# A change to a kernel

A Trainium2 kernel in raw Bass. Each change is traced through the code before it is run; then its result is given, and at the end why.

## The inputs

From the reference program:

~~~python
D_MODEL = 1024
BATCH = 1
SEQ = 256
DEPTH = 1
N_HEADS = 8
HEAD_DIM = 64
N_KV = 2
GQA = N_HEADS // N_KV
CMP_BLOCK = 32
CMP_STRIDE = 16
SLC_BLOCK = 64
N_SLC = 16
WINDOW = 512
Q_BLOCK = 128
SLC_Q_BLOCK = 64
FORCE_SCORE = 1e4
SCALE = 1.0 / math.sqrt(HEAD_DIM)
CONV_WIDTH = D_MODEL
CONV_K = 3
D_FF = 4 * D_MODEL
EPS = 1e-6
NEG_INF = -1e30
QW = N_HEADS * HEAD_DIM
KVW = N_KV * HEAD_DIM
SPLITS = (QW, KVW, KVW, KVW, KVW, KVW, KVW, 3 * N_HEADS,
          CONV_WIDTH, CONV_WIDTH, CONV_WIDTH, D_MODEL, D_MODEL)
PROJ_WIDTH = sum(SPLITS)
SPLIT_POINTS = tuple(int(v) for v in np.cumsum(SPLITS)[:-1])
N_MEM = 256
CONV_CH = D_MODEL
CONV_WIDTH_2 = 31
HEAD_DIM_2 = D_MODEL // N_HEADS
ATTN_W = N_HEADS * HEAD_DIM_2
IDX_HEADS = 8
IDX_DIM = 64
TOPK_MAX = 256
X_HEADS = 4
X_HEAD_DIM = 128
X_W = X_HEADS * X_HEAD_DIM
D_FF_2 = 4 * D_MODEL
IN_SIZES = (CONV_CH, CONV_CH, ATTN_W, ATTN_W, ATTN_W, IDX_HEADS * IDX_DIM, IDX_DIM, IDX_HEADS, D_MODEL, D_MODEL)
def setup_inputs(seed=0):
    out = dict(first_inputs(seed))
    for name, value in second_inputs(seed + 1).items():
        if name != "x":
            out[name + "_2"] = value
    return out
def setup_inputs(seed=0):
    import zlib
    import numpy as np
    out = dict(_drawn_inputs(seed))
    spreads = {}
    factors = {'q_norm_g': 3.203,
     'k_norm_g': 3.974,
     'cmp_pos_k': 8.0,
     'norm_mix_g_2': 5.628,
     'b_gate_2': 8.0,
     'conv_b_2': 6.58,
     'conv_ln_g_2': 8.0,
     'conv_ln_b_2': 8.0,
     'norm_x_g_2': 8.0,
     'norm_mem_g_2': 8.0,
     'norm_ffn_g_2': 11.317,
     'norm_final_g_2': 8.061}
    for name, (base, spread) in spreads.items():
        noise = np.random.default_rng([zlib.crc32(name.encode()), seed]).standard_normal(out[name].shape)
        drawn = base * np.exp(spread * noise) if base else spread * noise
        out[name] = __import__('jax').numpy.asarray(drawn.astype(out[name].dtype))
    for name, factor in factors.items():
        out[name] = (out[name] * factor).astype(out[name].dtype)
    return out
~~~

## The kernel

This version passes the check below. Parts that the changes do not touch are left out, as marked.

~~~python
import itertools
from contextlib import ExitStack
import numpy as np
import concourse.bass as bass
from concourse import mybir
F32 = mybir.dt.float32
F32R = mybir.dt.float32r
ALU = mybir.AluOpType
ACT = mybir.ActivationFunctionType
AX = mybir.AxisListType
P = 128
D = 1024
# ... lines 13 to 28 left out
N_X, N_MEM, N_2, N_MIX, N_XA, N_FFN, N_END = range(7)
T_X, T_M1, T_MEM, T_2, T_MIX, T_M2, T_XA, T_FFN = range(8)
POW = {n: i for i, n in enumerate((N_X, N_MEM, N_MIX, N_XA, N_END))}
END_PARTS = (((1, 1, 0, 512), (1, 2, 512, 1024)), ((0, 1, 0, 320), (1, 3, 640, 1024), (0, 2, 320, 640)))
TURN = {s: i for i, s in enumerate((T_M1, T_2, T_MIX, T_M2, T_XA, T_FFN))}
GAIN = {T_X: "norm1", T_MEM: "normmem", T_2: "norm2", T_MIX: "normmix", T_XA: "normx", T_FFN: "normffn"}
PE_CONV = 5
HALVES = ("b1_c0", "mk", "b2_cg0", "b2_ca0")
def build(nc, A, out):
    ctx = ExitStack()
    with ctx:
        def sb(name, cols, dt=F32):
            return ctx.enter_context(nc.sbuf_tensor(name, [P, cols], dt))
        def sem(name):
            return ctx.enter_context(nc.semaphore(name))
# ... lines 44 to 46 left out
        XT = sb("XT", 8 * 512, F32R)
        ZO = sb("ZO", 16 * 512, F32R)
        ZT, OT = ZO[:, 0:8 * 512], ZO[:, 8 * 512:16 * 512]
        X = sb("X", 2 * D)
# ... lines 51 to 54 left out
        PB = [ctx.enter_context(nc.psum_tensor(f"pb{i}", [P, 512], F32)) for i in range(8)]
# ... lines 56 to 65 left out
        KXT = work(0, "KXT", 1024)[:, :].rearrange("p (h n) -> p h n", h=4)
# ... lines 67 to 112 left out
        QX = work(W0, "QX", 1024)[:, :].rearrange("p (h n) -> p h n", h=4)
        S5 = work(W0 + 1024, "S5", 2048)[:, :].rearrange("p (i n) -> p i n", i=4)
        P5 = work(W0 + 6144, "P5", 2048)[:, :].rearrange("p (i n) -> p i n", i=4)
# ... lines 116 to 124 left out
        st_end = [0]
        def st(n):
            st_end[0] += n
            assert st_end[0] <= 800
            return ST[:, st_end[0] - n:st_end[0]]
        NS = [{(t, i): st(1) for t in range(2) for i in range(2)} for _ in range(7)]
# ... lines 131 to 137 stand in the diff
        ggv = GG.rearrange("p (t b h) -> p t b h", t=2, b=3)
        CM, CSUM, CRI, CGI = st(16), st(16), st(16), st(16)
        KSS, KSA, KRS = st(1)[0:30, :], st(1)[0:30, :], st(1)[0:30, :]
        IM, INM, ISM, IRI, IGI = ([st(2) for _ in range(4)] for _ in range(5))
        M8 = [[st(8), st(8)] for _ in range(2)]
        WI = st(16)
        units = []
        first, count, kind = {}, {}, {}
        order = []
        def group(name, how, w, n0, n=512, kts=8, kt0=0):
            first[name], count[name], kind[name] = len(units), kts // 2, how
            order.append(name)
            for k in range(0, kts, 2):
                a = w[(kt0 + k) * P:(kt0 + k + 2) * P, n0:n0 + n].rearrange("(k p) n -> p k n", p=P)
                units.append(([(a, 0, n)], 2, n))
        w_in, w_in2 = A["w_in"], A["w_in_2"]
        group("b1_q", "rows", w_in, 0)
        group("b1_kv", "rows", w_in, 512)
# ... lines 156 to 176 left out
        group("mv", "rows", A["wx_kv_2"], 512)
        def conv_groups(i):
            group(f"b2_cg{i}", "cols", w_in2, 1024 + 512 * i)
            group(f"b2_ca{i}", "cols", w_in2, 512 * i)
        conv_groups(0)
        group("b2_qi", "cols", w_in2, 5120)
        ki = w_in2[:, 5632:5696].rearrange("(k p) n -> p k n", p=P)
        wi = w_in2[:, 5696:5704].rearrange("(k p) n -> p k n", p=P)
        first["b2_ki"], count["b2_ki"], kind["b2_ki"] = len(units), 1, "one"
        order.append("b2_ki")
        units.append(([(ki, 0, 64), (wi, 64, 8)], 8, 72))
        conv_groups(1)
        for nm, o in (("k", 3072), ("q", 2048)):
            for i in range(2):
                group(f"b2_{nm}{i}", "cols", w_in2, o + 512 * i)
        for nm, o in (("v", 4096), ("gc", 5704), ("ga", 6728)):
            for i in range(2):
                group(f"b2_{nm}{i}", "rows", w_in2, o + 512 * i)
# ... lines 195 to 205 stand in the diff
        NU = len(units)
        raw_in = [sem(f"raw_landed{i}") for i in range(NRAW)]
        landed, n_raw = [], [0] * NRAW
        for u, (parts, _, _) in enumerate(units):
            n_raw[u % NRAW] += 16 * len(parts)
            landed.append(n_raw[u % NRAW])
        hi, lo = sem("w_hi_made"), sem("w_lo_made")
        unit_done, tile_done = sem("unit_done"), sem("tile_done")
        out_a, out_d = sem("tile_out_act"), sem("tile_out_dve")
        by_act = {"b1_q", "b1_kv", "b1_w", "b1_c1", "b1_gb0", "b1_gb1", "b1_ga0", "b1_ga1", "mv", "b2_cg1", "b2_qi", "b2_ki", "b2_k0", "b2_k1", "b2_q0", "b2_q1", "b2_v0", "b2_v1"}
        tile_at, out_at, bank_of, bank_free = {}, {}, {}, {}
        n_tile, n_out, begin, left = 0, {"a": 0, "d": 0}, 0, [None] * 4
        for name in order:
            end = (unit_done, first[name] + count[name])
            n = {"rows": 2, "cols": 4, "one": 1, "down": 2 if "_dn7" in name else 0}[kind[name]]
# ... lines 221 to 232 stand in the diff
                    bank_of[name, t] = 4 + 2 * int(name[-1]) + t
                    continue
                b = (begin + t) % 4
                bank_of[name, t], bank_free[name, t], left[b] = b, left[b], out_at[name, t]
            begin += n if kind[name] in ("rows", "one") else 0
        x_in, mem_in = [sem("x_landed0"), sem("x_landed1")], [sem("mem_landed0"), sem("mem_landed1")]
        xt_in = [sem(f"x_columns_landed{i}") for i in range(4)]
        mt_in, kx_scaled = sem("mem_columns_landed"), sem("cross_keys_scaled")
        dr_made, rx_done, rx_out = sem("factor_diagonals"), sem("factor_rows"), sem("factor_rows_copied")
        cst_in, prm_in, cb_in, wc_in = sem("consts_landed"), sem("params_landed"), sem("consts2_landed"), sem("wcmp_landed")
        left_out, halves_in, gs_made = sem("left_halves_copied"), sem("halves_multiplied"), sem("conv_gates_made")
        zeros = sem("zeros_made")
        first_in, first_k = [sem(f"first_k_tile_landed{u}") for u in range(3)], [sem(f"first_k_tile_made{u}") for u in range(3)]
        bg_in, gf_in, stored = sem("gate_bias_landed"), sem("final_gain_landed"), sem("stored")
        end_tile, end_x, end_g, end_upper = sem("end_tile"), sem("end_x"), sem("end_gained"), sem("end_upper_columns_added")
# ... lines 248 to 253 stand in the diff
        for s in range(8):
            for j in range(4):
                t_at[s, j] = t_at.get((s, j - 1) if j else (s - 1, 3), 0) + (2 if s in GAIN else 1)
        def t_ready(s):
            def ready(kt):
                if s in GAIN:
                    return t_lo, t_at[s, kt // 2] - 1 + kt % 2
                return t_lo, t_at[s, kt // 2]
            return ready
        dve_step, act_step = sem("dve_step"), sem("act_step")
        q_sq, q_mean, q_rs, q_scaled, g_exp, g_made = (sem(x) for x in (
            "q_squares", "q_mean", "q_factor", "q_scaled", "gate_exp", "gate_made"))
        qk_t, qk_out, k_twice = sem("qk_turned"), sem("qk_copied"), sem("keys_twice")
        kcv_out, kct_zero, kp_made, comp, kc_out, kc_mean, kc_rs, kc_scaled, kc_t, kct_out = (sem(x) for x in (
            "kcv_copied", "kct_zeroed", "kp_made", "compressed", "kc_copied", "kc_mean", "kc_factor", "kc_scaled", "kc_turned", "kct_copied"))
        cs_done, cs_sub, cs_exp, cs_p, pc_t, pc_out = (sem(x) for x in (
            "cmp_scores", "cmp_less_max", "cmp_exp", "cmp_p", "cmp_p_turned", "cmp_p_copied"))
        sc_done, sc_max, sc_exp, sc_ri, sc_p, pt_done, pt_out, pv_done = (sem(x) for x in (
            "scores", "scores_max", "scores_exp", "scores_factor", "scores_p", "p_turned", "p_copied", "pv_summed"))
        sc_biased = sem("scores_biased")
        pair_done, o_hi, o_lo = sem("pair_summed"), sem("o_hi_made"), sem("o_lo_made")
        z_hi, z_lo = sem("z_hi_made"), sem("z_lo_made")
        gate, mixed = sem("gates_made"), sem("mixed")
        right, h_sq, h_hi, h_lo = sem("right_half_copied"), sem("h_squared"), sem("h_hi_made"), sem("h_lo_made")
        ix_done, ix_relu, ix_sum, sel_made = sem("index_scores"), sem("index_relu"), sem("index_summed"), sem("selection")
        wi_t, wi_out, ki_moved = sem("wi_turned"), sem("wi_copied"), sem("ki_moved")
        wq_made, u4_zero, cv_done, y_made, cv_out = (sem(x) for x in (
            "conv_blocks_made", "u4_zeroed", "conv_tile_done", "y_made", "conv_copied"))
        u4_in = sem("u4_landed")
        ln_tiles, ln_sum, ln_mu, ln_sub, ln_sq, ln_sqs, ln_var, ln_sd, ln_norm, silu_done = (sem(x) for x in (
            "ln_tiles_summed", "ln_summed", "ln_mean", "ln_less_mean", "ln_square", "ln_squares_summed", "ln_var", "ln_sd",
            "ln_normed", "silu_done"))
        xs_done, xs_neg, xs_exp, xs_p, xp_t, xp_out, xv_done = (sem(x) for x in (
# ... lines 287 to 298 left out
        def sync_program(e):
            xv = A["x"].rearrange("o (t p) d -> p (o t) d", p=P)
            memv = A["mem_2"].rearrange("o (t p) d -> p (o t) d", p=P)
            def load(u):
                parts, nk, n = units[u]
                view = raw[u % NRAW][:, 0:nk * n].rearrange("p (k n) -> p k n", k=nk)
                for src, c0, w in parts:
                    e.dma_start(view[:, :, c0:c0 + w], src).then_inc(raw_in[u % NRAW], 16)
            def load_columns(i):
                a, b = ((0, 264), (264, 520), (520, 1032), (1032, 2056))[i]
                e.dma_start(XG[:, a:b], A[f"xt{i}"]).then_inc(xt_in[i], 16)
            def load_k(u, k):
                e.dma_start(raw[u][:, 512 * k:512 * k + 512], A["w_first"][2 * u + k]).then_inc(raw_in[u] if k else first_in[u], 16)
# ... lines 312 to 323 left out
            for u in range(NRAW, NU):
                if u in (6, 7):
                    t = u - 6
                    e.dma_start(X[:, t * D:t * D + D], xv[:, t, :]).then_inc(x_in[t], 16)
                if u == 8:
                    e.dma_start(CST[:, :], A["consts"]).then_inc(cst_in, 16)
                if u == 9:
                    e.dma_start(PR[:, 8:NPRM], A["params"][:, 8:NPRM]).then_inc(prm_in, 16)
                if u == 13:
                    e.dma_start(WC, A["wcmp"].rearrange("p (w j e) -> p w j e", w=2, j=16)).then_inc(wc_in, 16)
                if u == 16:
                    e.dma_start(CB[:, :], A["consts2"]).then_inc(cb_in, 16)
                if u == b1 + 46:
                    e.wait_ge(pv_done, 16)
                    e.dma_start(MT[:, :], A["memt"]).then_inc(mt_in, 16)
# ... lines 339 to 354 left out
                if u == f2 + 24:
                    e.wait_ge(xv_done, 4)
                    e.dma_start(GF[:, :], A["norm_final_g_2"].broadcast_to([P, D])).then_inc(gf_in, 16)
# ... lines 358 to 366 left out
        def tensor_program(e):
            def mm(o, l, r, start, stop):
                return e.matmul(o, l, r, start=start, stop=stop, skip_group_check=True)
            def turn(o, s):
                n = s.shape[0]
                return e.transpose(o, s, ident[0:n, 0:n])
            def weights(u):
                e.wait_ge(lo, u + 1)
                return weight_tiles(u)
            def weight_tiles(u):
                _, nk, n = units[u]
                return (whi[u % NW][:, 0:nk * n].rearrange("p (k n) -> p k n", k=nk),
                        wlo[u % NW][:, 0:nk * n].rearrange("p (k n) -> p k n", k=nk))
            def wait_bank(name, t):
                if bank_free[name, t]:
                    e.wait_ge(*bank_free[name, t])
            def first_rows(name, T):
                for u in range(count[name] - 1):
                    h, l = weight_tiles(u)
                    for k in range(2):
                        kt = 2 * u + k
                        e.wait_ge(*((hi, u + 1) if k else (first_k[u], 1)))
                        for part in range(2):
                            e.wait_ge((t_hi, t_lo)[part], kt + 1)
# ... lines 391 to 399 left out
                    i.then_inc(unit_done, 1)
            def rows(name, T, ready, *sides, begin=0):
                last = count[name] - 1
                for q in range(begin, count[name]):
# ... lines 404 to 406 left out
                    for t, k in ([(t, k) for t in range(2) for k in range(2)] if q == last else
# ... lines 408 to 418 left out
                        if k == 1 and t == 1:
                            i.then_inc(unit_done, 1)
                        elif q == last and k == 1:
                            i.then_inc(tile_done, 1)
                    for s in sides:
                        next(s, None)
            def cols_pair(name, T, ready, *sides):
                last = count[name] - 1
                for q in range(count[name]):
# ... lines 428 to 445 left out
                    for f in range(4):
                        if by_tile:
                            long_products(f)
                        for k in range(2):
                            kt = 2 * q + k
                            i = mm(PB[bank_of[name, f]][:, 0:256], l[:, k, f * P:f * P + P],
                                   T[:, kt * 512:kt * 512 + 256], False, q == last and k == 1)
                        if f == 3:
                            i.then_inc(unit_done, 1)
                        elif q == last:
                            i.then_inc(tile_done, 1)
                    for s in sides:
# ... lines 458 to 464 stand in the diff
                        o = PB[bank_of[name, f]][:, 0:256]
                        if q == 0:
                            wait_bank(name, f)
                        for k in range(2):
                            kt = 2 * q + k
                            if f == 0:
                                e.wait_ge(*ready(kt))
                            a = kt * 512
                            mm(o, h[:, k, f * P:f * P + P], T[:, a:a + 256], kt == 0, False)
                            mm(o, h[:, k, f * P:f * P + P], T[:, a + 256:a + 512], False, False)
                            i = mm(o, l[:, k, f * P:f * P + P], T[:, a:a + 256], False, q == last and k == 1)
                        if f == 3:
                            i.then_inc(unit_done, 1)
                        elif q == last:
                            i.then_inc(tile_done, 1)
                    for s in sides:
                        next(s, None)
            def turn_tiles(s, j, src, free=None):
                if free:
                    e.wait_ge(*free)
                for k in range(2):
                    for t in range(2):
                        c = t * D + (2 * j + k) * P
                        i = turn(PB[4 + j][:, k * 256 + t * P:k * 256 + t * P + P], src[:, c:c + P])
                i.then_inc(turned, 1)
            def now(steps):
                for _ in steps:
# ... lines 492 to 497 left out
                e.wait_ge(cst_in, 16)
                e.wait_ge(dr_made, 2)
                mm(PB[4][:, 0:256], ones, DR[:, :], True, True).then_inc(rx_done, 1)
                yield
            def turn_block1():
                yield
# ... lines 504 to 511 stand in the diff
                yield
                e.wait_ge(t_lo, t_at[T_M1, 0])
                e.wait_ge(dr_made, 4)
                mm(PB[4][:, 0:256], ones, DR[:, :], True, True).then_inc(rx_done, 1)
                for _ in range(4):
                    yield
                e.wait_ge(rx_out, 2)
# ... lines 519 to 526 stand in the diff
                yield
            def turn_mix():
                for _ in range(3):
                    yield
                for j in range(4):
                    rows_scaled(j)
                    turn_tiles(T_MIX, j, XS, out_at[f"f1_dn7_{j // 2}", j % 2])
                yield
            def turn_block2():
                yield
# ... lines 537 to 544 stand in the diff
                for _ in range(5):
                    yield
# ... lines 547 to 554 stand in the diff
                yield
            def turn_ffn():
                for j in range(2):
                    e.wait_ge(*out_at["xo0", 1])
                    turn_tiles(T_FFN, j, X, (o_lo, 12 + j + 1))
                yield
                yield
                for j in range(2, 4):
                    e.wait_ge(*out_at["xo1", 1])
                    turn_tiles(T_FFN, j, X, (o_lo, 12 + j + 1))
                yield
            def attention1():
                for s in range(STEPS1):
# ... lines 568 to 586 left out
                    if s == 6:
                        e.wait_ge(kc_scaled, 1)
                        e.wait_ge(kcv_out, 4)
                        turn(PB[7][:, 0:30], KCN[0:30, :]).then_inc(kc_t, 1)
# ... lines 591 to 802 left out
            i.then_inc(unit_done, 1)
            side, taps = attention2(), conv_taps()
            for name in ("b2_cg1", "b2_ca1", "b2_k0", "b2_k1", "b2_q0", "b2_q1"):
                cols(name, XT, ready, side, taps)
# ... lines 807 to 812 left out
            now(side)
            for i in range(2):
                rows(f"b2_wa{i}", OT, lambda kt: (o_lo, 4 + kt + 1), norm)
            now(norm)
            rows("b2_wc0", ZT, lambda kt: (z_lo, 8 + kt + 1))
            side = turn_block2()
# ... lines 819 to 825 stand in the diff
                e.wait_ge(*out_at["xq", h])
                e.wait_ge(kx_scaled, 4)
                for t in range(2):
                    i = mm(o[:, 256 * t:256 * t + 256], QX[:, h, t * P:t * P + P], KXT[:, h, :], t == 0, t == 1)
                i.then_inc(xs_done, 1)
            def cross_turn(h):
# ... lines 832 to 838 stand in the diff
                e.wait_ge(xp_out, h + 1)
# ... lines 840 to 871 stand in the diff
            side = turn_ffn()
            rows("xo1", OT, lambda kt: (o_lo, 12 + kt + 1), side)
            ffn("f2", T_FFN, side)
        def scalar_program(e):
            n_act = [0]
            def step(i):
                i.then_inc(act_step, 1)
                n_act[0] += 1
            def copy(o, i, scale=1.0):
                return e.activation(o, i, ACT.Copy, scale=scale)
            made = [0]
            def make_hi():
                u = made[0]
                if u == NU:
                    return
                made[0] += 1
                _, nk, n = units[u]
                c = nk * n
                e.wait_ge(raw_in[u % NRAW], landed[u])
                if u >= NW:
                    e.wait_ge(unit_done, u - NW + 1)
                copy(whi[u % NW][:, 0:c], raw[u % NRAW][:, 0:c]).then_inc(hi, 1)
            owed = [0]
# ... lines 895 to 907 left out
            def copy_col(name, f, dst):
                e.wait_ge(*tile_at[name, f])
                copy(dst, PB[bank_of[name, f]][:, 0:256]).then_inc(out_a, 1)
# ... lines 911 to 913 left out
            def copy_left(name, f, dst):
                e.wait_ge(*tile_at[name, f])
                copy(dst, PB[bank_of[name, f]][:, 0:256]).then_inc(left_out, 1)
            def copy_out(name, t, dst, scale=1.0):
                e.wait_ge(*tile_at[name, t])
                copy(dst, PB[bank_of[name, t]][:, 0:units[first[name]][2]], scale).then_inc(out_a, 1)
            def norm_square(n, src, i, t, dump=None):
                a = t * D + 512 * i
                e.activation(in_xs(i, t) if dump is None else dump, src[:, a:a + 512], ACT.Square,
                             accum_out=NS[n][t, i]).then_inc(squares, 1)
            def in_xs(i, t):
                return XS[:, t * D + 512 * i:t * D + 512 * i + 512]
            def make_t_hi(s, j, T):
# ... lines 927 to 932 left out
                else:
                    d = T[:, 2 * j * 512:(2 * j + 2) * 512].rearrange("p (k h n) -> p k h n", k=2, h=2)
                    copy(d[:, :, 0, :], PB[4 + j][:, :].rearrange("p (k n) -> p k n", k=2)).then_inc(t_hi, 1)
# ... lines 936 to 1019 left out
            def head_squares(n):
                c0, nh, a = ((0, 8, 0), (768, 2, 1024), (1024, 2, 1280))[n]
# ... lines 1022 to 1024 left out
            def attention1():
                e.activation(GE.rearrange("p (t n) -> p t n", t=2), QKV[:, :, 1280:1304], ACT.Exp,
                             scale=-1.0).then_inc(g_exp, 1)
# ... lines 1028 to 1066 left out
            def exps(j, base):
                post = 2.0 ** -(head_of(j)[0] + 1) if base == 0 else 1.0
                e.wait_ge(sc_max, base + j + 1)
                for t, (c0, c1) in enumerate(SEG):
                    i = e.activation(SM[j % 4][:, c0:c1], SM[j % 4][:, c0:c1], ACT.Exp, bias=INM[j % 4][:, t:t + 1],
                                     scale=post, accum_out=ISM[j % 4][:, t:t + 1])
# ... lines 1073 to 1122 left out
            def attention2():
                for s in range(46):
# ... lines 1125 to 1127 left out
                    if s % 2 == 0 and 2 <= s < 10:
                        for h in (s - 2, s - 1):
# ... lines 1130 to 1132 left out
                            e.activation(SM[h % 4][:, :], PB[4 + h % 2][:, 0:384], ACT.Relu,
                                         scale=0.125).then_inc(ix_relu, 1)
# ... lines 1135 to 1144 left out
            def conv_outs():
                for _ in range(16):
                    yield
                for n in range(8 - PE_CONV):
                    e.wait_ge(cv_done, n + 1)
                    e.activation(YC[:, PE_CONV + n, :], PB[6 + n % 2][:, 0:256], ACT.Identity,
                                 bias=prm("convb2", PE_CONV + n)).then_inc(cv_out, 1)
                    yield
                    yield
            def conv_norm():
# ... lines 1155 to 1168 left out
                for f in range(8):
                    e.activation(YC[:, f, :], YC[:, f, :], ACT.Silu, scale=prm("lng", f),
                                 bias=prm("lnb", f)).then_inc(silu_done, 1)
# ... lines 1172 to 1188 left out
            for j in range(4):
                for k in range(2):
# ... lines 1191 to 1196 left out
                    if j < 3:
                        e.wait_ge(raw_in[j] if k else first_in[j], 16)
                        copy(whi[j][:, 512 * k:512 * k + 512], raw[j][:, 512 * k:512 * k + 512]).then_inc(
# ... lines 1200 to 1202 left out
            for n, (name, c0, w) in enumerate((("b1_q", 0, 512), ("b1_kv", 512, 512), ("b1_w", 1024, 280))):
# ... lines 1204 to 1212 left out
                for t in range(2):
                    e.wait_ge(factor, t + 1)
# ... lines 1215 to 1230 left out
            for nm, G in (("ga", GA), ("gb", GB)):
                for i in range(2):
# ... lines 1233 to 1235 left out
                    for t in range(2):
                        g = G[:, t * D + 512 * i:t * D + 512 * i + 512]
                        if nm == "gb" and i:
                            e.wait_ge(*tile_at["b1_gb1", t])
                            e.activation(g, PB[bank_of["b1_gb1", t]][:, :], ACT.Sigmoid, scale=NR[N_X][t]).then_inc(out_a, 1)
# ... lines 1241 to 1265 left out
            for t in range(2):
                e.wait_ge(factor, 2 * POW[N_MEM] + t + 1)
# ... lines 1268 to 1278 left out
            copy(KW[0:72, :], PB[bank_of["b2_ki", 0]][0:72, 0:256]).then_inc(out_a, 1)
# ... lines 1280 to 1300 left out
            run("b2_wa0", norm)
            sigmoid(GC2, lambda t: out_at["b2_gc1", t])
            sigmoid(GA2, lambda t: out_at["b2_ga1", t])
            run("b2_wa1", norm)
            run("b2_wc0", norm)
            now(norm)
# ... lines 1307 to 1320 stand in the diff
                for t in range(2):
                    i = e.activation(S5[:, h, 256 * t:256 * t + 256], PB[4 + h][:, 256 * t:256 * t + 256], ACT.Exp,
                                     bias=INM[h][:, t:t + 1], scale=XR[:, t:t + 1], accum_out=ISM[h][:, t:t + 1])
# ... lines 1324 to 1340 stand in the diff
            e.activation(DG[0:1, 256:257], DG[0:1, 257:258], ACT.Sqrt)
            ffn("f2", side)
            def end_square(n, t, a, b, acc):
                e.wait_ge(end_x, n)
                e.activation(MSQ[:, a:b], X[:, t * D + a:t * D + b], ACT.Square, accum_out=acc).then_inc(end_sq, 1)
            def end_factor_root(t, last):
                e.wait_ge(end_sum, t + 1)
                e.activation(NMEAN[N_END][t], last, ACT.Sqrt, bias=NSUM[N_END][t]).then_inc(end_root, 1)
            def end_scale(t):
                e.wait_ge(end_g, t + 1)
                e.wait_ge(factor, 2 * POW[N_END] + t + 1)
                for i, n, a, b in END_PARTS[t]:
                    if i == 1:
                        copy(XS[:, t * D + a:t * D + b], XS[:, t * D + a:t * D + b], NR[N_END][t]).then_inc(end_out[1], 1)
                if t == 1:
                    _, n, a, b = END_PARTS[1][1]
# ... lines 1357 to 1368 left out
        def vector_program(e):
            n_dve = [0]
            def step(i):
                i.then_inc(dve_step, 1)
                n_dve[0] += 1
            def after_step():
                e.wait_ge(dve_step, n_dve[0])
            made = [0]
            def make_lo():
                u = made[0]
                if u == NU:
                    return
                made[0] += 1
                _, nk, n = units[u]
                c = nk * n
                e.wait_ge(hi, u + 1)
                e.tensor_tensor(wlo[u % NW][:, 0:c], raw[u % NRAW][:, 0:c], whi[u % NW][:, 0:c].bitcast(F32),
                                ALU.subtract).then_inc(lo, 1)
            owed = [0]
# ... lines 1388 to 1408 left out
            def mean(n, t, sums):
                e.wait_ge(squares, sums)
                step(e.tensor_tensor(NSUM[n][t], NS[n][t, 0], NS[n][t, 1], ALU.add))
                after_step()
                e.tensor_scalar(NMEAN[n][t], NSUM[n][t], 1.0 / D, EPS, ALU.mult, ALU.add).then_inc(summed, 1)
            def norm_rows(n, src, dst):
                for t in range(2):
                    mean(n, t, 4 * n + 3 + t)
                for i in range(2):
                    for t in range(2):
                        if i == 0:
                            e.wait_ge(factor, 2 * POW[n] + t + 1)
                        c = slice(t * D + 512 * i, t * D + 512 * i + 512)
                        e.tensor_scalar(dst[:, c], src[:, c], NR[n][t], None, ALU.mult).then_inc(scaled, 1)
# ... lines 1423 to 1431 left out
            def make_t_lo(s, j, T):
                e.wait_ge(t_hi, t_at[s, j])
                if s in GAIN:
                    for k in range(2):
                        a = (2 * j + k) * 512
                        e.scalar_tensor_tensor(
                            out=T[:, a + 256:a + 512], in0=PB[4 + j][:, k * 256:k * 256 + 256],
                            scalar=prm(GAIN[s], 2 * j + k), in1=T[:, a:a + 256].bitcast(F32), op0=ALU.mult,
                            op1=ALU.subtract).then_inc(t_lo, 1)
                else:
                    d = T[:, 2 * j * 512:(2 * j + 2) * 512].rearrange("p (k h n) -> p k h n", k=2, h=2)
                    e.tensor_tensor(d[:, :, 1, :], PB[4 + j][:, :].rearrange("p (k n) -> p k n", k=2),
                                    d[:, :, 0, :].bitcast(F32), ALU.subtract).then_inc(t_lo, 1)
            def turn_block1():
                for t in range(2):
                    e.wait_ge(factor, 2 * POW[N_MEM] + t + 1)
                    e.tensor_scalar(DR[:, t * P:t * P + P], ident, NR[N_MEM][t], None, ALU.mult).then_inc(dr_made, 1)
# ... lines 1449 to 1459 left out
                for j in range(4):
                    for kt in (2 * j, 2 * j + 1):
                        a = kt * 512
                        e.wait_ge(t_hi, t_at[T_MEM, j] - 1 + kt % 2)
                        e.scalar_tensor_tensor(out=OT[:, a + 256:a + 512], in0=MT[:, kt * 256:kt * 256 + 256],
                                               scalar=prm(GAIN[T_MEM], kt), in1=OT[:, a:a + 256].bitcast(F32),
                                               op0=ALU.mult, op1=ALU.subtract).then_inc(t_lo, 1)
# ... lines 1467 to 1474 left out
            def turn_block2():
# ... lines 1476 to 1481 left out
                for j in range(2, 4):
                    make_t_lo(T_M2, j, XT)
                for _ in range(5):
                    yield
                for j in range(2):
# ... lines 1487 to 1502 stand in the diff
                yield
                for j in range(2):
                    make_t_lo(T_FFN, j, XT)
                yield
                yield
# ... lines 1508 to 1510 left out
            def biased(j, base):
# ... lines 1512 to 1524 left out
                e.tensor_scalar(INM[b], IM[b], -post, None, ALU.mult).then_inc(sc_max, 1)
            def factors(j, base):
                b = j % 4
                e.wait_ge(sc_exp, base + j + 1)
                if base:
                    e.reciprocal(IRI[b], ISM[b]).then_inc(sc_ri, 1)
                else:
                    step(e.reciprocal(IRI[b], ISM[b]))
                    after_step()
                    e.tensor_tensor(IGI[b], IRI[b], ggv[:, :, 1 + head_of(j)[1], head_of(j)[0]], ALU.mult).then_inc(sc_ri, 1)
# ... lines 1535 to 1545 left out
            def head_scale(n):
                c0, nh = ((0, 8), (768, 2), (1024, 2))[n]
# ... lines 1548 to 1558 left out
            def attention1():
# ... lines 1560 to 1562 left out
                e.reciprocal(GG, GE).then_inc(g_made, 1)
# ... lines 1564 to 2002 left out
            def cross_query(f):
                e.wait_ge(*tile_at["xq", f])
                e.tensor_copy(QX[:, f, :], PB[bank_of["xq", f]][:, 0:256]).then_inc(out_d, 1)
            def cross_max(h):
                e.wait_ge(xs_done, h + 1)
                step(e.tensor_reduce(IM[h], PB[4 + h][:, :].rearrange("p (t n) -> p t n", t=2), AX.X, ALU.max))
                after_step()
                e.scalar_tensor_tensor(out=INM[h], in0=IM[h], scalar=-1.0, in1=XR, op0=ALU.mult,
                                       op1=ALU.mult).then_inc(xs_neg, 1)
            def cross_scale(h):
                e.wait_ge(xs_exp, h + 1)
                step(e.reciprocal(IRI[h], ISM[h]))
                after_step()
                for t in range(2):
# ... lines 2017 to 2042 stand in the diff
            run("xo1", side)
            add_x("xo1", 1)
            ffn("f2", side)
            e.wait_ge(unit_done, first["f2_dn6_1"] + 2)
            e.scalar_tensor_tensor(out=X[:, D + 768:2 * D], in0=PB[7][:, 256:512], scalar=NR[N_FFN][1],
                                   in1=X[:, D + 768:2 * D], op0=ALU.mult, op1=ALU.add).then_inc(end_upper, 1)
            e.wait_ge(gf_in, 16)
            def end_add(n, t, a, b, bank):
                c = slice(t * D + a, t * D + b)
                e.wait_ge(end_tile, n)
                e.scalar_tensor_tensor(out=X[:, c], in0=PB[bank][:, a % 512:(b - 1) % 512 + 1],
                                       scalar=NR[N_FFN][t], in1=X[:, c], op0=ALU.mult, op1=ALU.add).then_inc(end_x, 1)
            def end_gain(n, t, a, b):
                c = slice(t * D + a, t * D + b)
                e.wait_ge(end_x, n)
                return e.scalar_tensor_tensor(out=XS[:, c], in0=X[:, c], scalar=float(D) ** 0.5, in1=GF[:, a:b],
# ... lines 2059 to 2067 left out
            def end_factor(t):
                e.wait_ge(end_root, t + 1)
                e.reciprocal(NR[N_END][t], NMEAN[N_END][t]).then_inc(factor, 1)
# ... lines 2071 to 2084 left out
            e.scalar_tensor_tensor(out=MSQ[:, 768:1024], in0=X[:, D + 768:2 * D], scalar=1.0, in1=X[:, D + 768:2 * D],
                                   op0=ALU.mult, op1=ALU.mult, accum_out=NLAST).then_inc(end_sq, 1)
# ... lines 2087 to 2089 left out
            e.wait_ge(factor, 2 * POW[N_END] + 2)
            for i, n, a, b in END_PARTS[1]:
                if i == 0:
                    h = XS[:, D + a:D + b]
                    e.tensor_scalar(h, h, NR[N_END][1], None, ALU.mult).then_inc(end_out[0], 1)
        def pool_program(e):
# ... lines 2096 to 2098 left out
            def norm(n):
                for t in range(2):
                    e.wait_ge(summed, 2 * POW[n] + t + 1)
                    power(NR[n][t], NMEAN[n][t], P, 1).then_inc(factor, 1)
# ... lines 2103 to 2118 left out
        def _(e):
            sync_program(e)
        @block.tensor
        def _(e):
            tensor_program(e)
        @block.scalar
        def _(e):
            scalar_program(e)
        @block.vector
        def _(e):
            vector_program(e)
        @block.gpsimd
        def _(e):
# ... lines 2132 to 2139 left out
    for c0, t, n in ((0, 0, 128), (128, 1, 256)):
# ... lines 2141 to 2154 left out
def kernel(**inputs):
    import concourse.bacc as bacc
    from concourse.bass_utils import run_bass_kernel_spmd
    I = {k: np.asarray(v) for k, v in inputs.items()}
# ... lines 2159 to 2190 left out
    A = {k: nc.dram_tensor(f"in_{k}", v.shape, mybir.dt.from_np(v.dtype), kind="ExternalInput").ap()
# ... lines 2192 to 2196 left out
~~~

## The check

Each version is built for the chip and then run in the instruction-level simulator with its race detector on. The run must end, and the outputs must be finite and agree with the reference within bounds. A version can fail by a data race, a semaphore race, a deadlock, NaN or inf, wrong values, a read of memory that it has not written, or a refusal by the build. The simulator fills memory that was never written with NaN and refuses most reads of bytes that still belong to an earlier tile. The race detector takes semaphore waits and drains, with what follows from them, as order. Queue order serves between TensorE's matmuls and transposes, except in the row-tile case below; on another engine it does not order a compute instruction's write after an earlier compute instruction's read, whatever the distance. It also counts as data races, when nothing orders them, two engines on one PSUM bank and 32-partition quadrant, reads included; two matmuls from different row tiles of one tiling mode into one bank and quadrant; and two Pool instructions in which different Q7 cores both read or both write the same 16 partitions, the cores being counted from each operand's start partition. A wait on an engine's compute instruction covers its earlier compute instructions. Most reads of SBUF or PSUM bytes last written under another tensor's name are refused, padding included.

## Change 1, to the kernel above

~~~diff
--- before.py
+++ after.py
@@ -131,7 +131,8 @@
         NLAST = st(1)
         NSUM = [[st(1) for t in range(2)] for _ in range(7)]
         NMEAN = [[st(1) for t in range(2)] for _ in range(7)]
-        NR = [[st(1) for t in range(2)] for _ in range(7)]
+        NR2 = [st(2) for _ in range(7)]
+        NR = [[v[:, t:t + 1] for t in range(2)] for v in NR2]
         SS, SA, RS = ([st(16), st(4), st(4)] for _ in range(3))
         XR = st(2)
         GG, GE = st(48), st(48)
@@ -195,11 +196,11 @@
         for nm, w in (("wa", A["w_attn_out_2"]), ("wc", A["w_conv_out_2"]), ("wm", A["w_mix_out_2"])):
             for i in range(2):
                 group(f"b2_{nm}{i}", "rows", w, 512 * i)
-        group("xq", "cols", A["wx_q_2"], 0, kts=4)
-        count["xq"] = 4
-        for i in range(2):
-            a = A["wx_q_2"][4 * P:8 * P, 256 * i:256 * i + 256].rearrange("(k p) n -> p k n", p=P)
-            units.append(([(a, 0, 256)], 4, 256))
+        first["xq"], count["xq"], kind["xq"] = len(units), 4, "cols"
+        order.append("xq")
+        for h, n, kt0, kts in ((0, 2, 0, 4), (2, 1, 0, 8), (0, 2, 4, 4), (3, 1, 0, 8)):
+            a = A["wx_q_2"][kt0 * P:(kt0 + kts) * P, h * P:(h + n) * P].rearrange("(k p) n -> p k n", p=P)
+            units.append(([(a, 0, n * P)], kts, n * P))
         for i in range(2):
             group(f"xo{i}", "rows", A["wx_o_2"], 512 * i, kts=4)
         ffn_groups("f2", A["w_ff1_2"], A["w_ff2_2"])
@@ -221,12 +222,12 @@
             for t in range(n):
                 if t == n - 1:
                     tile_at[name, t] = end
-                elif name == "xq" and t == 1:
+                elif name == "xq" and t == 2:
                     tile_at[name, t] = (unit_done, first[name] + 3)
                 else:
                     n_tile += 1
                     tile_at[name, t] = (tile_done, n_tile)
-                by = "a" if name in by_act or name == "xq" and t % 2 == 0 else "d"
+                by = "a" if name in by_act or name == "xq" and t == 0 else "d"
                 n_out[by] += 1
                 out_at[name, t] = (out_a if by == "a" else out_d, n_out[by])
                 if kind[name] == "down":
@@ -248,6 +249,7 @@
         end_sq, end_sum, end_root = sem("end_squares"), sem("end_others_summed"), sem("end_root")
         end_out = [sem("end_left"), sem("end_right")]
         xr_made = sem("cross_scale_made")
+        last_done, last_neg, last_exp, last_p = (sem(x) for x in ("last_scores", "last_max", "last_exps", "last_ps"))
         squares, summed, factor, scaled = sem("squares_summed"), sem("mean_made"), sem("factor_made"), sem("rows_scaled")
         turned, t_hi, t_lo = sem("turned"), sem("turned_hi"), sem("turned_lo")
         t_at = {}
@@ -458,7 +460,7 @@
                         next(s, None)
             def cols(name, T, ready, *sides):
                 last = count[name] - 1
-                for q in range(count[name] if name != "xq" else 2):
+                for q in range(count[name]):
                     u = first[name] + q
                     h, l = weights(u)
                     for f in range(4):
@@ -504,8 +506,8 @@
                 for j in range(2):
                     e.wait_ge(mixed, 2)
                     turn_tiles(T_M1, j, GB)
-                    yield
-                yield
+                for _ in range(3):
+                    yield
                 for j in range(2, 4):
                     e.wait_ge(mixed, 4)
                     turn_tiles(T_M1, j, GB)
@@ -519,8 +521,8 @@
                 for j in range(2):
                     e.wait_ge(*out_at["b1_wo0", 1])
                     turn_tiles(T_2, j, X, (t_lo, t_at[T_M1, j]))
-                    yield
-                yield
+                for _ in range(3):
+                    yield
                 for j in range(2, 4):
                     e.wait_ge(*out_at["b1_wo1", 1])
                     turn_tiles(T_2, j, X, (t_lo, t_at[T_M1, j]))
@@ -537,8 +539,8 @@
                 for j in range(2):
                     e.wait_ge(mixed, 6)
                     turn_tiles(T_M2, j, GC2, (ln_var, 1))
-                    yield
-                yield
+                for _ in range(3):
+                    yield
                 for j in range(2, 4):
                     e.wait_ge(mixed, 8)
                     turn_tiles(T_M2, j, GC2)
@@ -547,8 +549,8 @@
                 for j in range(2):
                     e.wait_ge(*out_at["b2_wm0", 1])
                     turn_tiles(T_XA, j, X, (t_lo, t_at[T_M2, j]))
-                    yield
-                yield
+                for _ in range(3):
+                    yield
                 for j in range(2, 4):
                     e.wait_ge(*out_at["b2_wm1", 1])
                     turn_tiles(T_XA, j, X, (t_lo, t_at[T_M2, j]))
@@ -819,7 +821,18 @@
             rows("b2_wc1", ZT, lambda kt: (z_lo, 8 + kt + 1), side)
             for i in range(2):
                 rows(f"b2_wm{i}", XT, t_ready(T_M2), side)
-            cols("xq", XT, t_ready(T_XA), side)
+            def cross_query(h, u, k0, c0, kts, end=None):
+                hi_w, lo_w = weights(first["xq"] + u)
+                o, c = PB[bank_of["xq", h]][:, 0:256], slice(c0, c0 + P)
+                for k, kt in enumerate(kts):
+                    if kt == 0:
+                        wait_bank("xq", h)
+                    e.wait_ge(*t_ready(T_XA)(kt))
+                    mm(o, hi_w[:, k0 + k, c], XT[:, kt * 512:kt * 512 + 256], kt == 0, False)
+                    mm(o, hi_w[:, k0 + k, c], XT[:, kt * 512 + 256:kt * 512 + 512], False, False)
+                    i = mm(o, lo_w[:, k0 + k, c], XT[:, kt * 512:kt * 512 + 256], False, kt == 7)
+                if end:
+                    i.then_inc(*end)
             def cross_scores(h):
                 o = PB[4 + h]
                 e.wait_ge(t_lo, t_at[T_XA, h])
@@ -832,7 +845,7 @@
                 e.wait_ge(xs_p, h + 1)
                 for k in range(2):
                     for t in range(2):
-                        i = turn(PB[h][:, 256 * k + P * t:256 * k + P * t + P],
+                        i = turn(PB[bank_of["xq", h]][:, 256 * k + P * t:256 * k + P * t + P],
                                  S5[:, h, 256 * t + P * k:256 * t + P * k + P])
                 i.then_inc(xp_t, 1)
             def cross_values(h):
@@ -840,32 +853,40 @@
                 for k in range(2):
                     i = mm(PB[4 + h][:, 0:256], VX[:, k, h * P:h * P + P], P5[:, h, 256 * k:256 * k + 256], k == 0, k == 1)
                 i.then_inc(xv_done, 1)
-            for h in range(4):
-                if h % 2 == 0:
-                    hi_w, lo_w = weights(first["xq"] + 2 + h // 2)
-                o = PB[bank_of["xq", h]][:, 0:256]
-                for k in range(4):
-                    kt, c = 4 + k, slice(P * (h % 2), P * (h % 2) + P)
-                    if h == 0:
-                        e.wait_ge(*t_ready(T_XA)(kt))
-                    mm(o, hi_w[:, k, c], XT[:, kt * 512:kt * 512 + 256], False, False)
-                    mm(o, hi_w[:, k, c], XT[:, kt * 512 + 256:kt * 512 + 512], False, False)
-                    i = mm(o, lo_w[:, k, c], XT[:, kt * 512:kt * 512 + 256], False, k == 3)
-                if h % 2:
-                    i.then_inc(unit_done, 1)
-                    next(side, None)
-                else:
-                    i.then_inc(tile_done, 1)
-                if h in (1, 2):
-                    cross_scores(h - 1)
+            def last_scores():
+                for t in range(2):
+                    if t:
+                        e.wait_ge(t_lo, t_at[T_XA, 3])
+                    e.wait_ge(*out_at["xq", 3])
+                    o = PB[7 if t else bank_of["xq", 3]][:, 0:256]
+                    mm(o, QX[:, 3, t * P:t * P + P], KXT[:, 3, :], True, True).then_inc(last_done, 1)
+            def last_turn():
+                for t in range(2):
+                    e.wait_ge(last_p, t + 1)
+                    for k in range(2):
+                        i = turn(PB[bank_of["xq", 3]][:, 256 * k + P * t:256 * k + P * t + P],
+                                 S5[:, 3, 256 * t + P * k:256 * t + P * k + P])
+                i.then_inc(xp_t, 1)
+            low, high = range(4), range(4, 8)
+            cross_query(0, 0, 0, 0, low)
+            next(side, None)
+            cross_query(1, 0, 0, P, low, (unit_done, 1))
+            cross_query(2, 1, 0, 0, low)
+            cross_query(0, 2, 0, 0, high, (tile_done, 1))
+            cross_query(1, 2, 0, P, high, (tile_done, 1))
+            cross_scores(0)
+            cross_query(2, 1, 4, 0, high, (unit_done, 2))
+            cross_scores(1)
+            cross_query(3, 3, 0, 0, low)
             cross_scores(2)
-            cross_scores(3)
+            cross_query(3, 3, 4, 0, high, (unit_done, 1))
             cross_turn(0)
             cross_turn(1)
+            last_scores()
             cross_values(0)
             cross_turn(2)
             cross_values(1)
-            cross_turn(3)
+            last_turn()
             cross_values(2)
             cross_values(3)
             rows("xo0", OT, lambda kt: (o_lo, 12 + kt + 1))
@@ -1307,14 +1328,13 @@
             side = turn_block2()
             for name in ("b2_wc1", "b2_wm0", "b2_wm1"):
                 run(name, side)
-            for q in range(4):
+            for q in range(3):
                 if owed[0]:
                     owed[0] = 0
                     make_hi()
                 next(side, None)
-                if q < 3:
+                if q < 2:
                     make_hi()
-            owed[0] = 1
             copy_col("xq", 0, QX[:, 0, :])
             def cross_exp(h):
                 e.wait_ge(xs_neg, h + 1)
@@ -1324,17 +1344,22 @@
                 i.then_inc(xs_exp, 1)
             def cross_copy(h):
                 e.wait_ge(xp_t, h + 1)
-                copy(P5[:, h, :], PB[h][:, :]).then_inc(xp_out, 1)
-            cross_exp(0)
-            copy_col("xq", 2, QX[:, 2, :])
-            cross_exp(1)
-            cross_exp(2)
+                copy(P5[:, h, :], PB[bank_of["xq", h]][:, :]).then_inc(xp_out, 1)
+            for h in range(3):
+                cross_exp(h)
             cross_copy(0)
-            cross_exp(3)
-            for h in range(1, 4):
-                cross_copy(h)
+            cross_copy(1)
+            for t in range(2):
+                e.wait_ge(last_neg, t + 1)
+                e.activation(S5[:, 3, 256 * t:256 * t + 256], PB[7 if t else bank_of["xq", 3]][:, 0:256], ACT.Exp,
+                             bias=INM[3][:, t:t + 1], scale=XR[:, t:t + 1], accum_out=ISM[3][:, t:t + 1]).then_inc(last_exp, 1)
+            cross_copy(2)
             for h in range(4):
+                if h == 1:
+                    cross_copy(3)
                 make_o_hi(h, 4 + h, (xv_done, h + 1))
+            make_hi()
+            owed[0] = 1
             run("xo0")
             side = turn_ffn()
             run("xo1", side)
@@ -1487,16 +1512,13 @@
                     make_t_lo(T_XA, j, XT)
                     yield
                 yield
+                for t in range(2):
+                    mean(N_XA, t, 4 * N_XA + 3 + t)
                 for j in range(2, 4):
                     make_t_lo(T_XA, j, XT)
                 yield
-                for t in range(2):
-                    mean(N_XA, t, 4 * N_XA + 3 + t)
-                yield
-                for t in range(2):
-                    e.wait_ge(factor, 2 * POW[N_XA] + t + 1)
-                    i = e.tensor_scalar(XR[:, t:t + 1], NR[N_XA][t], 128.0 ** -0.5, None, ALU.mult)
-                i.then_inc(xr_made, 1)
+                e.wait_ge(factor, 2 * POW[N_XA] + 2)
+                e.tensor_scalar(XR, NR2[N_XA], 128.0 ** -0.5, None, ALU.mult).then_inc(xr_made, 1)
                 e.wait_ge(xr_made, 1)
                 yield
             def turn_ffn():
@@ -2017,26 +2039,38 @@
                     s = S5[:, h, 256 * t:256 * t + 256]
                     i = e.tensor_scalar(s, s, IRI[h][:, t:t + 1], None, ALU.mult)
                 i.then_inc(xs_p, 1)
-            for q in range(4):
+            for q in range(3):
                 if owed[0]:
                     owed[0] = 0
                     make_lo()
                 next(side, None)
-                if q < 3:
+                if q < 2:
                     make_lo()
-            owed[0] = 1
             cross_query(1)
             cross_max(0)
+            cross_query(2)
             cross_max(1)
             cross_scale(0)
-            cross_query(3)
             cross_max(2)
             cross_scale(1)
-            cross_max(3)
+            cross_query(3)
             cross_scale(2)
-            cross_scale(3)
+            for t in range(2):
+                e.wait_ge(last_done, t + 1)
+                step(e.tensor_reduce(IM[3][:, t:t + 1], PB[7 if t else bank_of["xq", 3]][:, 0:256], AX.X, ALU.max))
+                after_step()
+                e.scalar_tensor_tensor(out=INM[3][:, t:t + 1], in0=IM[3][:, t:t + 1], scalar=-1.0, in1=XR[:, t:t + 1],
+                                       op0=ALU.mult, op1=ALU.mult).then_inc(last_neg, 1)
+            for t in range(2):
+                e.wait_ge(last_exp, t + 1)
+                step(e.reciprocal(IRI[3][:, t:t + 1], ISM[3][:, t:t + 1]))
+                after_step()
+                v = S5[:, 3, 256 * t:256 * t + 256]
+                e.tensor_scalar(v, v, IRI[3][:, t:t + 1], None, ALU.mult).then_inc(last_p, 1)
             for h in range(4):
                 make_o_lo(h, 12 + h, 4 + h)
+            make_lo()
+            owed[0] = 1
             run("xo0")
             add_x("xo0", 0)
             side = turn_ffn()
~~~

### Trace

1. Hunks in order.
 - `NR2`: seven 2-column pieces of ST; `NR` becomes slices of them.
 - xq units: four of 1024 columns each, (heads 0,1; kt 0-3), (head 2; kt 0-7), (heads 0,1; kt 4-7), (head 3; kt 0-7).
 - `tile_at`/`out_at`: head 2 now ends at `first+3`; only head 0 is copied by ACT.
 - Four new semaphores, `last_*`; `cols` loses its xq special case.
 - PE yields regrouped in `turn_block1` and `turn_block2`.
 - PE cross attention: new query order, P turns into `bank_of["xq", h]`, and head 3 scores split over its query bank and PB[7].
 - ACT: two in-loop `make_hi` calls instead of three, new exp and copy order, one `make_hi` moved to the end.
 - DVE: means before the last T_XA low halves, one XR instruction, matching order, one `make_lo` moved.

2. Space and slices. The old NR took 14 columns, and `NR2` takes 7 × 2 = 14, so the 800-column limit sees no growth. `XR` and `NR2[N_XA]` are both [P,2]. Both columns are written by Pool before `e.wait_ge(factor, 2 * POW[N_XA] + 2)` passes. XR is followed by `e.wait_ge(xr_made, 1)`, so its later DVE reads are ordered; ACT gets it behind `xs_neg` or `last_neg`.

3. Unit shapes. 4 × 256 = 8 × 128 = 1024. `cross_query(2,1,4,0,high)` reads k0+k = 4..7 with kt 4..7, columns 0:128. `cross_query(1,2,0,P,high)` reads k 0..3 of a 256-wide unit, columns 128:256. Each head meets kt 0..7 once, with start at kt 0 and stop at 7. The heads sit in four different banks, so no start flag clears another open group.

4. Semaphore counts. With F = first["xq"], unit_done is F+1 after head 1's low half, F+3 after head 2's high half (an increment of 2), and F+4 after head 3. Head 2's tile waits F+3 and head 3's F+4. Heads 0 and 1 raise `tile_done` in numbered order. Is an increment of 2 legal on a matmul? The Trainium skill's overview lists "compute semaphores by 1" as a constraint. No printed line shows the builder's treatment of 2 on an engine instruction. This remains a risk without a printed refusal.

5. PE yields. `turn_block2`: next 1 reaches the first yield; next 2 turns M2 j=0,1; nexts 3 and 4 are empty; next 5 turns j=2,3; next 10 turns XA j=0,1; nexts 11 and 12 are empty. The three rows groups with four units each supply twelve. Next 13 comes after head 0's low half and turns XA j=2,3. Low queries need only kt 0..3, from next 10; high ones follow next 13. The bank waits `(t_lo, t_at[T_M2, j])` stay. In the M1 case j=1 keeps its mixed wait, which j=0 had already made at that place.

6. DVE side. From the five yields onward XA j=0 and j=1 take one next each and one is empty; the next after that gives the means and j=2,3, then XR. Assuming the hidden front lines leave DVE one next behind PE, q=0 is the empty one, q=1 gives means and low halves and q=2 gives XR, so three trips suffice. Could the earlier means block the low halves for ever? `mean` waits on ACT squares, whose place in ACT's `turn_block2` is left out. ACT squares read X and need no T_XA low halves, so a circle would need an ACT weight wait ahead of them.

7. Weight makers. `make_hi` for u waits `unit_done >= u-NW+1`. ACT makes the owed unit, one at q=0 and one at q=1, then copies head 0. PE's `cross_scores(0)` waits for that copy while unit_done is only F+1, since F+3 comes later. Does the q=1 make need F+2? If the owed unit needs F, q=0 needs F+1 and q=1 needs F+2, a deadlock. If the lead is one unit smaller, they need F-1, F and F+1, and all pass. The starting lead and NW are in omitted lines. The old loop made one more unit here, with F+3 available before scores(0); the new one moves exactly that make after `make_o_hi`. This point cannot be closed on the printed text.

8. Later waits, run through. DVE: query 1, max 0, query 2 (needs F+3, PE passes scores 0 first), max 1, scale 0, max 2, scale 1, query 3. PE: scores 1 needs query 1; scores 2 needs query 2 copied; head 3's high half ends at F+4. ACT does exp 0, 1, 2 on `xs_neg` 1..3, none waiting on query 3. No circle there.

9. Head 3. `last_scores` t=0 overwrites its query bank after `out_at["xq", 3]`; t=1 writes PB[7] after the XA j=3 low halves, which themselves wait for ACT's high ones. DVE reduces after `last_done` t+1, ACT exps after `last_neg` t+1, DVE scales after `last_exp` t+1. While ACT reads the query bank DVE may read PB[7]: different banks. `last_turn` writes all of the query bank only after `last_p` reaches 1 and then 2, behind exp and reduction. KXT was already waited for by `cross_scores(0)`. The reciprocal reads ACT's accumulator column behind `last_exp`, and `after_step` stands before the scaling.

10. Probability copies. Turn h uses its own query bank after `xs_p`, hence after the query copy. ACT copies 0 and 1, then the last exps, then 2; PE runs turns 0, 1, last scores, values 0, turn 2, values 1, last turn. ACT's copy 3 stands after `make_o_hi(0)`, which needs only values 0, so values 3 is reachable. `xp_out` values 1..4 precede values 0..3, all before xo0 and xo1 reuse the four query banks. PB[7] is rewritten by values 3 after the last exp.

11. Out counts: ACT raises `out_a` once for xq; DVE raises `out_d` for heads 1, 2, 3 in order, matching the numbering. The remaining makes follow the o halves, and each o half waits only for values already issued before xo0, so xo0's weights arrive.

12. Weighing: every data reuse closes. The riskiest access is `last_turn` over head 3's score bank, closed by `e.wait_ge(last_p, t + 1)`. Open are the weight lead in step 7, which would deadlock, and the increment of 2. No printed line makes either fail, so a pass is the forecast, with deadlock as the main alternative.

Verdict before the run: it passes the check (chance of passing: 68 in 100).

### Result

The version passed the check. It also gave the right result on a Trainium2 chip.

## Why change 1 passed

A near version failed with a data race:

~~~text
PsumBankConflict: PSUM bank conflict (core 0): PE WRITE(pb0) and the earlier Activation READ(pb0) both use PSUM bank 0, partitions 0-31, and nothing orders them: the earlier instruction is Activation instruction #650 and engine PE is only synchronized with Activation instructions through #649.
Prior Instruction I-8694 : ACT Activation wait:S[last_max]>=2 out=[dt.float32@S5_set+1792:[[2048, 128], [1, 256]], dt.float32@ST_set+331:[[800, 128], [1, 1]]] in=[dt.float32@pb0_set:[[512, 128], [1, 256]], dt.float32@ST_set+323:[[800, 128], [1, 1]], dt.float32@ST_set+144:[[800, 128], [1, 1]], 0] func=ActivationFunctionType.Exp  update:S[last_exps]++1
[cut]
~~~

From that version to this one (the hunks that bear on the fault; 4 others are left out):

~~~diff
--- before.py
+++ after.py
@@ -856,8 +856,8 @@
             def last_scores():
                 for t in range(2):
-                    if t == 0:
+                    if t:
                         e.wait_ge(t_lo, t_at[T_XA, 3])
                     e.wait_ge(*out_at["xq", 3])
-                    o = PB[bank_of["xq", 3] if t else 7][:, 0:256]
+                    o = PB[7 if t else bank_of["xq", 3]][:, 0:256]
                     mm(o, QX[:, 3, t * P:t * P + P], KXT[:, 3, :], True, True).then_inc(last_done, 1)
             def last_turn():
@@ -1352,5 +1352,5 @@
             for t in range(2):
                 e.wait_ge(last_neg, t + 1)
-                e.activation(S5[:, 3, 256 * t:256 * t + 256], PB[bank_of["xq", 3] if t else 7][:, 0:256], ACT.Exp,
+                e.activation(S5[:, 3, 256 * t:256 * t + 256], PB[7 if t else bank_of["xq", 3]][:, 0:256], ACT.Exp,
                              bias=INM[3][:, t:t + 1], scale=XR[:, t:t + 1], accum_out=ISM[3][:, t:t + 1]).then_inc(last_exp, 1)
             cross_copy(2)
@@ -2058,5 +2058,5 @@
             for t in range(2):
                 e.wait_ge(last_done, t + 1)
-                step(e.tensor_reduce(IM[3][:, t:t + 1], PB[bank_of["xq", 3] if t else 7][:, 0:256], AX.X, ALU.max))
+                step(e.tensor_reduce(IM[3][:, t:t + 1], PB[7 if t else bank_of["xq", 3]][:, 0:256], AX.X, ALU.max))
                 after_step()
                 e.scalar_tensor_tensor(out=INM[3][:, t:t + 1], in0=IM[3][:, t:t + 1], scalar=-1.0, in1=XR[:, t:t + 1],
~~~

The easiest place to break is head 3's query bank, where `last_turn` writes over score halves that ACT and DVE have read. In this version t=0 uses `bank_of["xq", 3]` and t=1 uses PB[7]. The first turns wait `e.wait_ge(last_p, t + 1)` with t=0. `last_p` 1 follows `last_exp` 1, which is raised by ACT's exp of that same bank, and that exp follows `last_neg` 1, after the maximum. So every reader of the bank is behind the wait.

In the near version the expression was `PB[bank_of["xq", 3] if t else 7]`: the query bank held t=1. The message's ACT instruction waits `last_max` >= 2 and reads pb0, so it is the second exp. The later PE write to pb0 was ordered only through ACT #649, while that exp is #650. The message cuts the PE instruction; it is likely the first turn of `last_turn`, entered at `last_p` 1, which covers only the first exp. The deciding rule, from the message and the PSUM page, is that two engines on one bank and quadrant need an order, reads included. The four hunks left out are not shown, and the message points to none of them.

The trace in hindsight. The forecast was right, and step 9 decided it. Its words "only after `last_p` reaches 1 and then 2" name the two stages: the first pair of turns writes the bank at `last_p` 1, enough because the bank's last reader is the first exp, and the second pair at 2. Step 11 holds: on ACT and on DVE the moved make stands after the o halves, and `run("xo0")` follows it. Step 7 rested on the left-out lead and step 6 on left-out front lines; step 2 took Pool's factor writes from the printed `norm`. The pass settles the lead for this build, and the increment of 2 in simulator and chip run.

To carry over. When a tile's two halves are split over two PSUM banks and one bank is reused under a stepwise wait, check that the first wait value covers the last reader of the reused bank.
